# A change to a kernel

A Trainium2 kernel in raw Bass. Each change is traced through the code before it is run; then its result is given, and at the end why.

## The inputs

From the reference program:

~~~python
D_MODEL = 1024
BATCH = 1
SEQ = 512
DEPTH = 2
N_MIXERS = 2
N_GDN_LAYERS = (DEPTH + N_MIXERS - 1) // N_MIXERS
N_MLA_LAYERS = DEPTH // N_MIXERS
GDN_HEADS = 8
GDN_HEAD_DIM = 128
GDN_KEY_DIM = GDN_HEADS * GDN_HEAD_DIM
GDN_VALUE_DIM = GDN_HEADS * GDN_HEAD_DIM
GDN_CONV = 4
GDN_CHUNK = 64
GDN_IN = 2 * GDN_KEY_DIM + 2 * GDN_VALUE_DIM + 2 * GDN_HEADS
MLA_HEADS = 8
MLA_NOPE = 128
MLA_ROPE = 64
MLA_V = 128
MLA_Q_RANK = 384
MLA_KV_RANK = 256
MLA_IN = MLA_Q_RANK + MLA_KV_RANK + MLA_ROPE
ROPE_THETA = 10000.0
Q_BLOCK = 128
D_FF = ((8 * D_MODEL + 3 * 256 - 1) // (3 * 256)) * 256
N_MOD = 6
EPS = 1e-6
CHUNK = 64
MEM_LEN = 256
NEG_INF = -1e30
A_Q_HEADS = 8
A_KV_HEADS = 2
A_HEAD_DIM = 64
A_WINDOW = 128
A_WIN_CHUNKS = A_WINDOW // CHUNK
A_WIDTH = A_Q_HEADS * A_HEAD_DIM
B_HEADS = 4
B_KEY_DIM = 128
B_VAL_DIM = 128
B_WIDTH = B_HEADS * B_VAL_DIM
ROT_BASE = 10000.0
C_WIDTH = D_MODEL
C_CONV = 3
X_HEADS = 4
X_HEAD_DIM = D_MODEL // X_HEADS
ODD_IN = 4 * C_WIDTH
def setup_inputs(seed=0):
    out = dict(first_inputs(seed))
    for name, value in second_inputs(seed + 1).items():
        if name != "x":
            out[name + "_2"] = value
    return out
def setup_inputs(seed=0):
    import zlib
    import numpy as np
    out = dict(_drawn_inputs(seed))
    spreads = {}
    factors = {'gdn_norm_g': 3.212,
     'mla_q_norm_g': 8.0,
     'mla_kv_norm_g': 6.393,
     'e_norm_2': 5.453,
     'e_sink_2': 64.0,
     'o_norm_2': 17.451,
     'o_conv_b_2': 64.0,
     'c_norm_2': 8.0,
     'c_mem_norm_2': 8.0,
     'final_norm_2': 29.912}
    for name, (base, spread) in spreads.items():
        noise = np.random.default_rng([zlib.crc32(name.encode()), seed]).standard_normal(out[name].shape)
        drawn = base * np.exp(spread * noise) if base else spread * noise
        out[name] = __import__('jax').numpy.asarray(drawn.astype(out[name].dtype))
    for name, factor in factors.items():
        out[name] = (out[name] * factor).astype(out[name].dtype)
    return out
~~~

## The kernel

This version passes the check below. Parts that the changes do not touch are left out, as marked.

~~~python
from contextlib import ExitStack, contextmanager
import numpy as np
import concourse.bass as bass
from concourse import mybir
ALU = mybir.AluOpType
ACT = mybir.ActivationFunctionType
AX_X = mybir.AxisListType.X
F32 = mybir.dt.float32
F32R = mybir.dt.float32r
I32 = mybir.dt.int32
P = 128
T = 512
TT = T // P
D = 1024
KD = D // P
FF = 2816
FK = FF // P
PARTS = ((0, 8), (8, 8), (16, 6))
MEM = 256
EPS = 1e-6
NEG = -1e30
# ... lines 22 to 51 stand in the diff
    rot_cos = np.concatenate([np.cos(ang)] * 2, 0)
    rot_sin = np.concatenate([np.sin(ang), -np.sin(ang)], 0)
    wide = [rot_cos, rot_sin]
# ... lines 55 to 61 left out
    cols = np.stack([np.tile(inv_rope, 4),
                     np.tile(np.repeat(np.array([1.0, -1.0], f), 32), 2)], 1).astype(f)
# ... lines 64 to 74 left out
SLAB0, USE0 = {}, {}
_s = _u = 0
for _name, _n in PLAN:
    SLAB0[_name], USE0[_name] = _s, _u
# ... lines 79 to 85 left out
PROB, PT = (8, 9), (10, 11)
VEC_ROWS = P + sum(n for _, n in VEC_B)
TWO_PI = 2 * np.pi
# ... lines 89 to 95 stand in the diff
    def __init__(self, eng, sem):
        self.eng, self.sem, self.base, self.off, self.n = eng, sem, 0, 0, 0
    def __call__(self, ins):
        ins.then_inc(self.sem, 1)
        self.n += 1
        return self.n
    def settle(self, n=None):
        self.eng.wait_ge(self.sem, self.off + self.base + (self.n if n is None else n))
# ... lines 104 to 113 left out
def build(nc, a, out):
    ctx = ExitStack()
    with ctx:
        def sb(name, shape, dt=F32):
            return ctx.enter_context(nc.sbuf_tensor(name, shape, dt))
# ... lines 119 to 131 left out
        adaw = [WIDE[:, 4 * n:4 * n + 4].rearrange("p (r a) t -> p r (a t)", r=ADA_ROWS) for n in range(2)]
        cbc = sb("cbc", [P, D])
        A = sb("A", [P, 18, T])
# ... lines 135 to 143 stand in the diff
        vec = sb("vec", [P, 2 * P])
        at, col = 0, {}
        for group, base in ((VEC_A, 0), (VEC_B, P)):
            at = base
# ... lines 148 to 154 left out
        zeros8, ones8 = sb("zeros8", [P, KD]), sb("ones8", [P, KD])
        cols2 = sb("cols2", [P, 2])
        bc8 = sb("bc8", [P, 3, 8])
# ... lines 158 to 165 stand in the diff
        chunk_decay = sb("chunk_decay", [P, 8])
        banks = [ctx.enter_context(nc.psum_tensor(f"bank{n}", [P, T], F32)) for n in range(8)]
        acc, SS, B3, B4, B5, B6, B7 = banks[:2], banks[2], *banks[3:]
# ... lines 169 to 173 left out
        slab_done = sem("slab_done")
        taken = [sem(f"taken{n}") for n in range(2)]
        ada_loaded = [sem(f"ada_loaded{n}") for n in range(2)]
        ada_summed, c_in = sem("ada_summed"), sem("c_in")
# ... lines 178 to 186 left out
        yt_ready, yh_ready, y_ready = sem("yt_ready"), sem("yh_ready"), sem("y_ready")
# ... lines 188 to 191 left out
        r_vt, r_qk, r_vtok, r_sc, r_scm, r_pv, r_osq, r_oss, r_ors = (
            sem(f"r_{n}") for n in ("vt", "qk", "vtok", "sc", "scm", "pv", "osq", "oss", "ors"))
# ... lines 194 to 207 stand in the diff
        def _(sp):
            def load(s, src, kc, cols=P):
                if s >= 2:
                    sp.wait_ge(w_split, s - 1)
                sp.dma_start(slab_view(stage[s % 2], kc, cols), src).then_inc(w_loaded[s % 2], 16)
            def load_ada(n):
                if n >= 2:
                    sp.wait_ge(ada_summed, n - 1)
                rows = a["ada_t"][n // ADA_LAYER].rearrange("(n r p) k -> n p r k", p=P, r=ADA_ROWS)
                sp.dma_start(adaw[n % 2], rows[n % ADA_LAYER]).then_inc(ada_loaded[n % 2], 16)
# ... lines 218 to 221 left out
            def ffn_loads(f):
                gate, up = by_cols(a["ffn_w_gate"][f]), by_cols(a["ffn_w_up"][f])
                for part, (k0, n) in enumerate(PARTS):
                    s0 = SLAB0[f"f{f}{part}up"]
                    for i in range(n):
# ... lines 227 to 233 stand in the diff
            sp.dma_start(A[:, 16, 0:P], a["vectors"][0:P, :]).then_inc(vec_in, 16)
            sp.dma_start(A[0:VEC_ROWS - P, 17, 0:P], a["vectors"][P:VEC_ROWS, :]).then_inc(vec_in, 16)
            sp.dma_start(A[:, 0:8].rearrange("p (t a) c -> p t (a c)", t=TT),
                         a["x"][0].rearrange("(t p) d -> p t d", p=P)).then_inc(x_in, 16)
            sp.dma_start(cbc[:], a["c"].broadcast_to((P, D))).then_inc(c_in, 16)
# ... lines 239 to 247 left out
            for n in range(2, ADA_HEAD):
                load_ada(n)
            vin = by_cols(win[:, 0:4 * D])
            def head_slabs(i):
# ... lines 252 to 266 stand in the diff
            v = by_cols(w[:, 0:5 * P])
            for j in range(5):
                load(s0 + j, v[j], KD)
# ... lines 270 to 333 left out
        def _(pe):
# ... lines 335 to 338 left out
            def halves(s, kc=KD, cols=P):
                return slab_view(wH[s % WSLOTS], kc, cols), slab_view(wL[s % WSLOTS], kc, cols)
# ... lines 341 to 379 left out
            def turn_over(bank, tiles, width=P):
                for n, tile in enumerate(tiles):
                    mm = pe.transpose(bank[:, n * width:(n + 1) * width], tile, ident)
                return mm
# ... lines 384 to 432 left out
            rows = VEC_ROWS - P
# ... lines 434 to 448 left out
            mm.then_inc(slab_done, 2)
            def gates_of_tokens():
                pe.wait_ge(g["abT"], 1)
                for t in range(TT):
                    mm = pe.transpose(B3[:, 16 * t:16 * t + 16], A[0:16, 12, t * P:(t + 1) * P], ident[0:16, 0:16])
                mm.then_inc(g["ab"], 1)
            def gate_sums():
# ... lines 456 to 551 stand in the diff
            residual("gdn_out", yH, yL, KD, y_ready, 8, 1)
            ffn(0, 2)
# ... lines 554 to 556 left out
            for j in range(5):
                pe.wait_ge(m["sq"], j + 1)
# ... lines 559 to 579 left out
            qn, qr, kn, kr, vt = A[:, 0:2], A[:, 2], A[:, 3:5], A[:, 5], A[:, 6:8].rearrange("p a (b c) -> p (a b) c", c=2 * P)
# ... lines 581 to 645 left out
            for i in range(0, 4):
                pe.wait_ge(m["g"], i + 1)
                def score(u, bank):
                    hh, t = u // TT, u % TT
# ... lines 650 to 656 stand in the diff
                def pv(u):
                    hh, t = u // TT, u % TT
# ... lines 659 to 764 left out
        def _(act):
# ... lines 766 to 768 left out
            def inv_sqrt(ready, count, out, in_, mean, times=1.0, load=True):
                if load:
                    act.preload_act_table_set(LN_EXP)
                act.wait_ge(ready, count)
                own(act.activation(out, in_, ACT.Ln, scale=mean, bias=EPS))
                own.settle()
                return act.activation(out, out, ACT.Exp, scale=-0.5, bias=float(np.log(times)))
# ... lines 776 to 805 left out
            def high_y(n, chunk, src=None):
                if src is None:
                    act.wait_ge(yt_ready, n - YT_SKIP[0] + 1)
                    src = yt[:]
                act.activation(yH[:, chunk, :], src, ACT.Copy).then_inc(yh_ready, 1)
            YT_SKIP = [0]
            def copy_sum(b, s, out, func=ACT.Copy, n=T, wait=slab_done):
                if func == ACT.Silu:
                    act.preload_act_table_set(SILU)
                act.wait_ge(wait, s + 1)
                act.activation(out, acc[b][:, 0:n], func).then_inc(taken[b], 1)
# ... lines 817 to 832 left out
            ab = B3[:, 0:64].rearrange("p (t h) -> p t h", h=16)
# ... lines 834 to 837 left out
            act.wait_ge(g["azb"], 1)
            own(act.activation(tmp8[:, 3], tmp8[:, 2], ACT.Exp, scale=-1.0))
            own.settle()
            act.activation(tmp8[:, 3], tmp8[:, 3], ACT.Ln, bias=1.0).then_inc(g["sp"], 1)
            act.wait_ge(g["gsum"], 1)
            gc = B4[:, 0:32].rearrange("p (t h) -> p t h", h=8)
# ... lines 844 to 899 stand in the diff
            residual("gdn_out", 1)
            norm("ffn0", modT[:, 24:32])
# ... lines 902 to 904 left out
            act.dma_start(A[:, 11].bitcast(I32), a["positions"].broadcast_to((P, T))).then_inc(wide_in, 16)
            act.dma_start(WIDE[:, 2:8], a["wide"].rearrange("p (a c) -> p a c", c=T)).then_inc(wide_in, 16)
# ... lines 907 to 920 left out
            def attend(base, units, scale, widths, sink=None, pt=None, load=False):
                for u in range(units + 1):
                    if u < units:
# ... lines 924 to 928 left out
                        ins = act.activation(A[:, PROB[u % 2], 0:n], (B3, B4)[u % 2][:, 0:n], ACT.Exp, scale=scale,
# ... lines 930 to 1055 left out
        def _(dve):
            own = Own(dve, dve_own)
            for b in range(2):
                dve.sem_inc(taken[b], 1)
            def per_tile(col4):
# ... lines 1061 to 1068 stand in the diff
                for row in rows:
                    at, w = n * ADA_ROWS + row, adaw[n % 2][:, row]
                    ins = dve.tensor_tensor_reduce(out=w, in0=w, in1=cbc[:], scale=1.0, scalar=vec[:, at:at + 1], op0=ALU.mult,
                                                   op1=ALU.add, accum_out=modT[:, at:at + 1])
                if ADA_ROWS - 1 in rows:
                    ins.then_inc(ada_summed, 1)
# ... lines 1075 to 1122 left out
            def low_y(n, chunk, src=None):
                dve.wait_ge(yh_ready, n + 1)
                dve.tensor_tensor(yL[:, chunk, :], yt[:] if src is None else src, yH[:, chunk, :].bitcast(F32),
                                  ALU.subtract).then_inc(y_ready, 1)
                dve.wait_ge(y_ready, n + 1)
            def ffn(f):
                for part, (k0, n) in enumerate(PARTS):
# ... lines 1130 to 1136 stand in the diff
                        dve.tensor_tensor(A[:, 1], acc[1][:], A[:, 0], ALU.mult).then_inc(taken[1], 1)
# ... lines 1138 to 1143 stand in the diff
            own(dve.memset(ones8[:], 1.0))
            dve.wait_ge(turned, 1)
            dve.tensor_copy(vec[:, 0:VEC_ROWS], B3[:, 0:VEC_ROWS]).then_inc(vec_ready, 1)
# ... lines 1147 to 1153 left out
            ab = B3[:, 0:64].rearrange("p (t h) -> p t h", h=16)
            dve.wait_ge(slab_done, 2)
            dve.tensor_copy(A[0:16, 12], B3[0:16, :]).then_inc(g["abT"], 1)
# ... lines 1157 to 1162 left out
            dve.tensor_tensor(tmp8[:, 2], tmp8[:, 1], tmp8[:, 2], ALU.max).then_inc(g["azb"], 1)
# ... lines 1164 to 1176 left out
            dve.tensor_tensor(tok[:, 3], B4[:, 32:64].rearrange("p (t h) -> p t h", h=8), tok[:, 0], ALU.subtract)\
               .then_inc(g["zab"], 2)
            dve.wait_ge(g["gexp"], 2)
            own(dve.tensor_tensor(tok[:, 2], tok[:, 1], tmp8[:, 0], ALU.mult))
# ... lines 1181 to 1277 stand in the diff
            gain_of(2, col["mix1"], 56)
            own(dve.tensor_tensor(gain2, col["final"], col["e_norm"], ALU.mult))
            gain_of(3, col["ffn1"], 80)
            own.settle()
            dve.sem_inc(mod_ready, 2)
# ... lines 1283 to 1484 left out
        scale = 2.0 ** (bits - 1 - np.floor(np.log2(x)))
# ... lines 1486 to 1519 left out
    square, wide, cols = tables()
# ... lines 1521 to 1529 left out
~~~

## The check

Each version is built for the chip and then run in the instruction-level simulator with its race detector on. The run must end, and the outputs must be finite and agree with the reference within bounds. A version can fail by a data race, a semaphore race, a deadlock, NaN or inf, wrong values, a read of memory that it has not written, or a refusal by the build. The simulator fills memory that was never written with NaN and refuses most reads of bytes that still belong to an earlier tile.

## Change 1, to the kernel above

~~~diff
--- before.py
+++ after.py
@@ -22,30 +22,29 @@
 SILU = "silu_and_others"
 LN_EXP = "natural_log_exp_and_others"
 CHUNK = 64
-LEVELS = 6
-TABLES = ["ident", "ones", "upto", "chunk_of", "decay_neg", "strict"] + \
-         [f"level{n}" for n in range(LEVELS)] + ["causal_neg", "band_neg0", "band_neg1", "first_neg1"]
+HALF = 64
+TABLES = ["ident", "ones", "upto", "decay_neg", "strict", "causal_neg", "band_neg0", "band_neg1"]
+HALF_TABLES = ["ident64"] + [f"level{n}" for n in range(6)]
 def tables():
     i = np.arange(P)
     row, col = i[:, None], i[None, :]
-    same = row // CHUNK == col // CHUNK
     t = {
         "ident": row == col,
         "ones": np.ones((P, P)),
-        "upto": same & (row <= col),
-        "chunk_of": same,
-        "decay_neg": np.where(same & (row <= col), 0.0, NEG),
-        "strict": same & (row < col),
+        "upto": row <= col,
+        "decay_neg": np.where(row <= col, 0.0, NEG),
+        "strict": row < col,
         "causal_neg": np.where(col <= row, 0.0, NEG),
         "band_neg0": np.where((row >= CHUNK) & (col < CHUNK), NEG, 0.0),
         "band_neg1": np.where((row < CHUNK) & (col >= CHUNK), NEG, 0.0),
-        "first_neg1": np.where((row < CHUNK) & (col >= CHUNK), NEG, 0.0),
     }
-    for n in range(LEVELS):
+    row, col = i[:, None] % HALF, i[None, 0:HALF]
+    t["ident64"] = row == col
+    for n in range(6):
         s = 1 << n
         below = (row // s == col // s + 1) & (col // s % 2 == 0)
-        t[f"level{n}"] = below.T if n == 0 else below
-    square = np.concatenate([np.asarray(t[name], np.float32) for name in TABLES], 1)
+        t[f"level{n}"] = (col // s == row // s + 1) & (row // s % 2 == 0) if n == 0 else below
+    square = np.concatenate([np.asarray(t[name], np.float32) for name in TABLES + HALF_TABLES], 1)
     f = np.float32
     inv = (f(1.0) / (f(10000.0) ** np.linspace(0.0, 1.0, 64, dtype=f))).astype(f)
     ang = (inv[:, None] * np.arange(T, dtype=f)[None, :]).astype(f).astype(np.float64)
@@ -89,7 +88,8 @@
 ADA_ROWS = 2
 ADA_HEAD = 8
 ADA_LAYER = 6 * D // (ADA_ROWS * P)
-ADA_FFN = 2 * ADA_LAYER - FK
+ADA_FFN = 20
+ADA_EDGE = [ADA_FFN + j * (2 * ADA_LAYER - ADA_FFN) // FK for j in range(FK + 1)]
 WSLOTS = 3
 SLAB = KD * P
 class Own:
@@ -135,9 +135,12 @@
         sq = sb("sq", [P, 2, T])
         tb = sb("tb", [P, 2, T])
         yt = sb("yt", [P, T])
-        vraw, osq, ors, head_out = yt[:], A[:, 7], A[:, 6], A[:, 12]
-        tab = sb("tab", [P, len(TABLES) * P])
+        vraw, osq, ors, head_out = yt[:], A[:, 11], A[:, 10], A[:, 11]
+        tab = sb("tab", [P, len(TABLES) * P + len(HALF_TABLES) * HALF])
         def table(name):
+            if name in HALF_TABLES:
+                at = len(TABLES) * P + HALF_TABLES.index(name) * HALF
+                return tab[:, at:at + HALF]
             n = TABLES.index(name)
             return tab[:, n * P:(n + 1) * P]
         ident, ones = table("ident"), table("ones")
@@ -158,8 +161,8 @@
         cw = sb("cw", [P, 24, 4])
         tok = sb("tok", [P, 5, TT, 8])
         tmp8 = sb("tmp8", [P, 4, TT, 8])
-        hs = sb("hs", [P, 5, TT])
-        cwh = sb("cwh", [P, 3, 4])
+        inv = sb("inv", [P, 2, TT * HALF])
+        Xs, XTs, Ps = inv[:, 0], inv[:, 1], A[:, 12, 0:TT * HALF]
         S = sb("S", [P, 2, P])
         mx, nm, esum, rinv = sb("mx", [P, 2]), sb("nm", [P, 2]), sb("esum", [P, 2]), sb("rinv", [P, 2])
         mss = sb("mss", [P, 4])
@@ -194,14 +197,18 @@
         x_memt, x_memp, x_memhi, x_vp, x_vtok, x_pv = (sem(f"x_{n}") for n in ("memt", "memp", "memhi", "vp", "vtok", "pv"))
         out_done = sem("out_done")
         g = {n: sem("g_" + n) for n in (
-            "abT", "ab", "gates", "gsum", "head", "conv", "silu", "sq", "ss", "rn", "rows", "kb", "dec", "erow", "gram",
-            "xt", "x", "xq", "o_ps", "p_ps", "p", "xp", "wtok", "tok", "wt_ps", "wt", "v_ps", "vn", "s_ps", "s", "osq", "oss",
-            "ors", "qd", "edec", "zab", "azb", "sp", "eb", "gexp")}
+            "abT", "ab", "gates", "gsum", "conv", "silu", "sq", "ss", "rn", "rows", "kb", "qn", "dec", "erow", "gram", "ktr",
+            "vtr", "xt", "x", "xq", "p_ps", "p", "xp", "tok", "v", "wt_ps", "wt", "v_ps", "vn", "s_ps", "s", "o_ps", "osq", "oss",
+            "ors", "gs", "qd", "edec", "zab", "azb", "sp", "eb", "gexp")}
         m = {n: sem("m_" + n) for n in (
             "c", "sq", "ss", "rs", "chi", "clo", "part", "q", "ang", "sin", "kvt", "vtok", "g", "mem")}
         block = ctx.enter_context(nc.Block())
         def slab_view(t, kc, cols=P):
             return t[:, 0:kc * cols].rearrange("p (k c) -> p k c", k=kc)
+        def own_block(t, tile, b):
+            return t[HALF * b:HALF * b + HALF, tile * P + HALF * b:tile * P + HALF * b + HALF]
+        def half_block(t, tile, b):
+            return t[HALF * b:HALF * b + HALF, tile * HALF:(tile + 1) * HALF]
         def by_cols(w, cols=P):
             return w.rearrange("(k p) (n c) -> n p k c", p=P, c=cols)
         @block.sync
@@ -227,7 +234,8 @@
                         load(s0 + i * 2, gate[k0 + i], KD)
                         load(s0 + i * 2 + 1, up[k0 + i], KD)
                         if f == 0:
-                            load_ada(ADA_FFN + k0 + i)
+                            for group in range(ADA_EDGE[k0 + i], ADA_EDGE[k0 + i + 1]):
+                                load_ada(group)
                     residual_loads(f"f{f}{part}down", a["ffn_w_down"][f][k0 * P:(k0 + n) * P, :], n)
             sp.dma_start(tab[:], a["square"]).then_inc(small_in, 16)
             sp.dma_start(cols2[:], a["cols"]).then_inc(small_in, 16)
@@ -252,15 +260,13 @@
                 for j in range(4):
                     load(SLAB0["gdn"] + i * 4 + j, vin[i + 8 * j], KD)
             def head_ada(i):
-                for j in range(2):
-                    load_ada(ADA_HEAD + i * 2 + j)
+                for n in range(ADA_HEAD + (3 * i + 1) // 2, ADA_HEAD + (3 * i + 4) // 2):
+                    load_ada(n)
             head_slabs(0)
             for i in range(0, 7):
                 head_ada(i)
                 head_slabs(i + 1)
             head_ada(7)
-            for n in range(ADA_LAYER, ADA_FFN):
-                load_ada(n)
             residual_loads("gdn_out", a["gdn_w_out"][0], KD)
             ffn_loads(0)
             s0, w = SLAB0["mla_in"], a["mla_w_in"][0]
@@ -456,96 +462,115 @@
                 pe.wait_ge(g["gates"], 1)
                 gflat = tok[:, 4].rearrange("p t h -> p (t h)")
                 pe.matmul(B4[:, 0:32], table("upto"), gflat, start=True, stop=True)
-                pe.matmul(B4[:, 32:64], table("chunk_of"), gflat, start=True, stop=True).then_inc(g["gsum"], 1)
-            q, k_, v, gs, E, dec, attn, LT, X, XT, ktok, wT, Pm, vn = (A[:, n] for n in range(14))
+                pe.matmul(B4[:, 32:64], ones, gflat, start=True, stop=True).then_inc(g["gsum"], 1)
+            q, k_, v, gs, E, dec, attn, LT, kdec, XT, ktok, wT, Pm, vn = (A[:, n] for n in range(14))
             def head_sums(i, chunks):
                 for pair in range(2):
                     pair_chunks(SLAB0["gdn"] + i * 4 + 2 * pair, USE0["gdn"] // 2 + i * 2 + pair,
                                 [c - 2 * KD * pair for c in chunks if c // (2 * KD) == pair])
             def head_squares(i):
-                for j, bank in enumerate((B3, B4)):
+                for j, bank in enumerate((B3, B7)):
                     pe.wait_ge(g["sq"], i * 2 + j + 1)
                     pe.matmul(bank[:], ones, sq[:, j, :], start=True, stop=True).then_inc(g["ss"], 1)
+            def head_rows(i):
+                if i:
+                    pe.wait_ge(g["s"], i * 3)
+                for t in range(TT):
+                    pe.matmul(SS[:, t * P:(t + 1) * P], tok[:, 4, t, i:i + 1].broadcast_to((P, P)), table("upto"), start=True, stop=True)
+                for t in range(TT):
+                    mm = pe.matmul(B5[:, t * P:(t + 1) * P], tok[:, 1, t, i:i + 1].broadcast_to((P, P)), ident, start=True, stop=True)
+                mm.then_inc(g["rows"], 1)
             def head(i, ahead):
                 def fill(*chunks):
                     if ahead:
                         head_sums(i + 1, range(*chunks))
-                fill(0, 7)
-                pe.wait_ge(g["head"], i + 1)
+                def blocks(bank, lhs, left, rhs, right, bs=(0, 1)):
+                    for t in range(TT):
+                        for b in bs:
+                            mm = pe.matmul(half_block(bank, t, b), left(lhs, t, b), right(rhs, t, b), start=True, stop=True)
+                    return mm
+                def on_ident(rhs, t, b):
+                    return rhs[HALF * b:HALF * b + HALF, HALF * b:HALF * b + HALF]
+                fill(0, 5)
+                pe.wait_ge(g["kb"], i + 1)
                 for t in range(TT):
-                    pe.matmul(B6[:, t * P:(t + 1) * P], hs[:, 4, t:t + 1].broadcast_to((P, P)), table("upto"), start=True, stop=True)
+                    c = slice(t * P, (t + 1) * P)
+                    mm = pe.matmul(B3[:, c], k_[:, c], Pm[:, c], start=True, stop=True)
+                mm.then_inc(g["gram"], 1)
+                fill(5, 7)
+                pe.wait_ge(g["qn"], i + 1)
+                if i:
+                    pe.wait_ge(g["ors"], i)
                 for t in range(TT):
-                    mm = pe.matmul(B5[:, t * P:(t + 1) * P], hs[:, 1, t:t + 1].broadcast_to((P, P)), ident, start=True, stop=True)
-                mm.then_inc(g["rows"], 1)
-                fill(7, 9)
-                pe.wait_ge(g["kb"], i + 1)
-                for bank, rhs in ((B3, Pm), (B4, q)):
-                    for t in range(TT):
-                        c = slice(t * P, (t + 1) * P)
-                        mm = pe.matmul(bank[:, c], k_[:, c], rhs[:, c], start=True, stop=True)
-                    mm.then_inc(g["gram"], 1)
-                pe.wait_ge(g["erow"], i + 1)
-                turn_over(B6, [vraw[:, t * P:(t + 1) * P] for t in range(TT)])
-                turn_over(B7, [k_[:, t * P:(t + 1) * P] for t in range(TT)]).then_inc(g["wtok"], 1)
-                fill(9, 10)
-                pe.wait_ge(g["xt"], i * LEVELS + 1)
-                turn_over(B5, [XT[:, t * P:(t + 1) * P] for t in range(TT)]).then_inc(g["xp"], 1)
-                fill(10, 12)
-                for n in range(1, LEVELS):
-                    pe.wait_ge(g["x"], i * (LEVELS - 1) + n)
-                    for t in range(TT):
-                        c = slice(t * P, (t + 1) * P)
-                        mm = pe.matmul(B3[:, c], LT[:, c], X[:, c], start=True, stop=True)
-                    mm.then_inc(g["p_ps"], 1)
-                    fill(10 + 2 * n, 12 + 2 * n)
-                    pe.wait_ge(g["p"], i * (LEVELS - 1) + n)
-                    if n < LEVELS - 1:
-                        for t in range(TT):
-                            c = slice(t * P, (t + 1) * P)
-                            mm = pe.matmul(B4[:, c], XT[:, c], Pm[:, c], start=True, stop=True)
-                        mm.then_inc(g["xq"], 1)
-                    for t in range(TT):
-                        c = slice(t * P, (t + 1) * P)
-                        mm = pe.matmul(B5[:, c], Pm[:, c], XT[:, c], start=True, stop=True)
-                    mm.then_inc(g["xp"], 1)
-                fill(10 + 2 * LEVELS, 3 * KD)
+                    c = slice(t * P, (t + 1) * P)
+                    mm = pe.matmul(B4[:, c], k_[:, c], q[:, c], start=True, stop=True)
+                mm.then_inc(g["gram"], 1)
+                turn_over(B7, [k_[:, t * P:(t + 1) * P] for t in range(TT)]).then_inc(g["ktr"], 1)
+                fill(7, 8)
+                pe.wait_ge(g["xt"], i * 7 + 1)
+                blocks(B5, XTs, half_block, ident, on_ident).then_inc(g["xp"], 1)
+                fill(8, 10)
+                for n in range(1, 6):
+                    pe.wait_ge(g["x"], i * 6 + n)
+                    blocks(B3, LT, own_block, Xs, half_block).then_inc(g["p_ps"], 1)
+                    fill(8 + 2 * n, 10 + 2 * n)
+                    if n == 2:
+                        if i:
+                            pe.wait_ge(yt_ready, i)
+                        turn_over(B6, [vraw[:, t * P:(t + 1) * P] for t in range(TT)]).then_inc(g["vtr"], 1)
+                    pe.wait_ge(g["p"], i * 6 + n)
+                    pe.wait_ge(g["xt"], i * 7 + n)
+                    blocks(B4, XTs, half_block, Ps, half_block, (0, 1) if n < 5 else (0,)).then_inc(g["xq"], 1)
+                    blocks(B5, Ps, half_block, XTs, half_block).then_inc(g["xp"], 1)
+                pe.wait_ge(g["x"], i * 6 + 6)
+                for t in range(TT):
+                    mm = pe.matmul(half_block(B3, t, 1), LT[0:HALF, t * P + HALF:(t + 1) * P], half_block(Xs, t, 0), start=True, stop=True)
+                mm.then_inc(g["p_ps"], 1)
+                fill(20, 22)
+                pe.wait_ge(g["p"], i * 6 + 6)
+                pe.wait_ge(g["xt"], i * 7 + 6)
+                for t in range(TT):
+                    mm = pe.matmul(half_block(B5, t, 0), half_block(Ps, t, 1), own_block(XT, t, 1), start=True, stop=True)
+                mm.then_inc(g["xp"], 1)
+                fill(22, 24)
                 pe.wait_ge(g["tok"], i + 1)
-                pe.wait_ge(g["xt"], i * LEVELS + LEVELS)
+                pe.wait_ge(g["xt"], i * 7 + 7)
                 for t in range(TT):
                     c = slice(t * P, (t + 1) * P)
                     mm = pe.matmul(B3[:, c], ktok[:, c], XT[:, c], start=True, stop=True)
                 mm.then_inc(g["wt_ps"], 1)
-                pe.wait_ge(g["wt"], i + 1)
-                for c in range(8):
-                    t, r = c // 2, 64 * (c % 2)
-                    rows, tile = slice(r, r + 64), slice(t * P, (t + 1) * P)
-                    ch = slice(64 * c, 64 * c + 64)
-                    mm = pe.matmul(B4[rows, tile], XT[:, ch], v[:, tile], start=True, stop=c == 0)
-                    if c:
-                        pe.wait_ge(g["s"], i * 7 + c)
-                        mm = pe.matmul(B4[rows, tile], wT[:, ch], S[:, c % 2, :], start=False, stop=True)
+                pe.wait_ge(g["v"], i + 1)
+                pe.wait_ge(g["qd"], i + 1)
+                for t in range(TT):
+                    c = slice(t * P, (t + 1) * P)
+                    mm = pe.matmul(B4[:, c], XT[:, c], v[:, c], start=True, stop=t == 0)
+                    if t:
+                        pe.wait_ge(g["wt"], i + 1)
+                        pe.wait_ge(g["s"], i * 3 + t)
+                        mm = pe.matmul(B4[:, c], wT[:, c], S[:, t % 2, :], start=False, stop=True)
                     mm.then_inc(g["v_ps"], 1)
-                    if c:
-                        pe.matmul(B6[:, ch], S[:, c % 2, :], E[:, ch], start=True, stop=False)
-                    else:
-                        pe.wait_ge(g["qd"], i + 1)
-                    fill(3 * KD + c, 3 * KD + c + 1)
-                    pe.wait_ge(g["vn"], i * 8 + c + 1)
-                    if c < 7:
-                        s4 = slice((c % 4) * P, (c % 4 + 1) * P)
-                        pe.matmul(B5[:, s4], X[rows, tile], vn[rows, tile], start=True, stop=True).then_inc(g["s_ps"], 1)
-                    mm = pe.matmul(B6[:, ch], vn[rows, tile], attn[rows, ch], start=c == 0, stop=True)
+                    if t:
+                        pe.matmul(B6[:, c], S[:, t % 2, :], E[:, c], start=True, stop=False)
+                    fill(24 + t, 25 + t)
+                    pe.wait_ge(g["vn"], i * 4 + t + 1)
+                    if t < TT - 1:
+                        pe.matmul(B5[:, c], kdec[:, c], vn[:, c], start=True, stop=True).then_inc(g["s_ps"], 1)
+                    mm = pe.matmul(B6[:, c], vn[:, c], attn[:, c], start=t == 0, stop=True)
                 mm.then_inc(g["o_ps"], 1)
                 if ahead:
                     head_squares(i + 1)
+                    head_rows(i + 1)
+                fill(28, 30)
                 pe.wait_ge(g["osq"], i + 1)
-                pe.matmul(B7[:], ones, osq, start=True, stop=True).then_inc(g["oss"], 1)
+                pe.matmul(B4[:], ones, osq, start=True, stop=True).then_inc(g["oss"], 1)
+                fill(30, 32)
             head_sums(0, range(KD))
             gates_of_tokens()
             head_sums(0, range(KD, 2 * KD))
             gate_sums()
             head_sums(0, range(2 * KD, 4 * KD))
             head_squares(0)
+            head_rows(0)
             for i in range(0, 7):
                 head(i, True)
             head(7, False)
@@ -650,7 +675,7 @@
                     half, c = slice(64 * hh, 64 * hh + 64), slice(t * P, (t + 1) * P)
                     if t == 0:
                         pe.matmul(bank[:, 0:P], A[half, 6, c], A[half, 13, c], start=True, stop=False)
-                        return pe.matmul(bank[:, 0:P], ident, table("first_neg1"), start=False, stop=True)
+                        return pe.matmul(bank[:, 0:P], ident, table("band_neg1"), start=False, stop=True)
                     pe.matmul(bank[:, 0:2 * P], A[half, 6, c], A[half, 13, (t - 1) * P:(t + 1) * P], start=True, stop=False)
                     n = TABLES.index("band_neg0")
                     return pe.matmul(bank[:, 0:2 * P], ident, tab[:, n * P:(n + 2) * P], start=False, stop=True)
@@ -844,56 +869,76 @@
             act.activation(tmp8[:, 0], gc, ACT.Exp).then_inc(g["gexp"], 1)
             act.wait_ge(g["zab"], 2)
             act.activation(tok[:, 3], tok[:, 3], ACT.Exp).then_inc(g["gexp"], 1)
-            q, k_, v, gs, E, dec, attn, LT, X, XT, ktok, wT, Pm, vn = (A[:, n] for n in range(14))
+            q, k_, v, gs, E, dec, attn, LT, kdec, XT, ktok, wT, Pm, vn = (A[:, n] for n in range(14))
             pads = A[:, 14:18].rearrange("p a c -> p (a c)")[:, 0:3 * 516].rearrange("p (n c) -> p n c", n=3)
-            def head_sums(i):
-                for j in range(3):
-                    copy_sum(j % 2, SLAB0["gdn"] + i * 4 + j, pads[:, j, 3:3 + T])
+            def head_sum(i, j):
+                row, b = (q, k_, vraw)[j], j % 2
+                act.wait_ge(slab_done, SLAB0["gdn"] + i * 4 + j + 1)
+                act.activation(pads[:, j, 3:3 + T], acc[b][:], ACT.Copy)
+                if i:
+                    act.wait_ge(*((g["qd"], i), (g["ktr"], i), (g["vtr"], i))[j])
+                act.activation(row, acc[b][:], ACT.Copy, scale=cw[:, j * 8 + i, 3:4]).then_inc(taken[b], 1)
             def head_silu(i, j):
                 row = (q, k_, vraw)[j]
                 act.wait_ge(g["conv"], i * 3 + j + 1)
                 act.activation(row, row, ACT.Silu).then_inc(g["silu"], 1)
-            def head_squares(i):
-                for j, row in enumerate((q, k_)):
-                    act.wait_ge(g["silu"], i * 3 + j + 1)
-                    act.activation(sq[:, j, :], row, ACT.Square).then_inc(g["sq"], 1)
+            def head_square(i, j):
+                act.wait_ge(g["silu"], i * 3 + 2 - j)
+                act.activation(sq[:, j, :], (k_, q)[j], ACT.Square).then_inc(g["sq"], 1)
             def head_rnorms(i):
-                for j, (bank, times) in enumerate(((B3, P ** -0.5), (B4, 1.0))):
+                for j, (bank, times) in enumerate(((B3, 1.0), (B7, P ** -0.5))):
                     inv_sqrt(g["ss"], i * 2 + j + 1, tb[:, j, :], bank[:], 1.0, times, load=j == 0).then_inc(g["rn"], 1)
-            def head(i, ahead):
+            def head_gate(i):
+                copy_sum(1, SLAB0["gdn"] + i * 4 + 3, gs)
+            def head_start(i):
+                head_rnorms(i)
                 act.wait_ge(g["dec"], i + 1)
                 act.activation(dec, dec, ACT.Exp).then_inc(g["edec"], 1)
-                act.activation(E, B6[:], ACT.Exp).then_inc(g["erow"], 1)
+                act.activation(E, SS[:], ACT.Exp).then_inc(g["erow"], 1)
+            def head_end(i, load):
+                inv_sqrt(g["oss"], i + 1, ors, B4[:], 1.0 / P, load=load).then_inc(g["ors"], 1)
+                act.wait_ge(yt_ready, i + 1)
+                high_y(i, i, head_out)
+            def head(i, ahead):
                 if ahead:
-                    head_sums(i + 1)
+                    head_sum(i + 1, 0)
+                    head_sum(i + 1, 1)
+                act.preload_act_table_set(SILU)
+                act.wait_ge(taken[1], USE0["gdn"] // 2 + i * 2 + 3)
+                act.activation(gs, gs, ACT.Silu).then_inc(g["gs"], 1)
+                if ahead:
+                    head_silu(i + 1, 0)
                 act.wait_ge(g["wt_ps"], i + 1)
                 act.activation(wT, B3[:], ACT.Copy, scale=-1.0).then_inc(g["wt"], 1)
-                if ahead:
-                    act.preload_act_table_set(SILU)
-                for c in range(8):
-                    rows, tile = slice(64 * (c % 2), 64 * (c % 2) + 64), slice(c // 2 * P, (c // 2 + 1) * P)
-                    act.wait_ge(g["v_ps"], i * 8 + c + 1)
-                    act.activation(vn[rows, tile], B4[rows, tile], ACT.Copy).then_inc(g["vn"], 1)
-                    if ahead and c in (3, 5, 7):
-                        head_silu(i + 1, (c - 3) // 2)
-                if ahead:
-                    head_squares(i + 1)
+                for t in range(TT):
+                    c = slice(t * P, (t + 1) * P)
+                    act.wait_ge(g["v_ps"], i * 4 + t + 1)
+                    act.activation(vn[:, c], B4[:, c], ACT.Copy).then_inc(g["vn"], 1)
+                    if ahead:
+                        if t == 0:
+                            head_sum(i + 1, 2)
+                            head_silu(i + 1, 1)
+                        elif t == 1:
+                            head_square(i + 1, 0)
+                        elif t == 2:
+                            head_square(i + 1, 1)
                 act.wait_ge(g["o_ps"], i + 1)
                 act.activation(osq, B6[:], ACT.Square).then_inc(g["osq"], 1)
                 if ahead:
-                    head_rnorms(i + 1)
-                inv_sqrt(g["oss"], i + 1, ors, B7[:], 1.0 / P, load=not ahead).then_inc(g["ors"], 1)
-                act.wait_ge(yt_ready, i + 1)
-                high_y(i, i, head_out)
+                    head_silu(i + 1, 2)
+                    head_start(i + 1)
+                head_end(i, not ahead)
                 if ahead:
-                    copy_sum(1, SLAB0["gdn"] + (i + 1) * 4 + 3, gs, ACT.Silu)
-                    act.preload_act_table_set(LN_EXP)
-            head_sums(0)
-            copy_sum(1, SLAB0["gdn"] + 3, gs, ACT.Silu)
+                    head_gate(i + 1)
+            for j in range(3):
+                head_sum(0, j)
+            head_gate(0)
+            act.preload_act_table_set(SILU)
             for j in range(3):
                 head_silu(0, j)
-            head_squares(0)
-            head_rnorms(0)
+            for j in range(2):
+                head_square(0, j)
+            head_start(0)
             for i in range(0, 7):
                 head(i, True)
             head(7, False)
@@ -1061,8 +1106,8 @@
                 return col4.unsqueeze(2).broadcast_to((P, TT, P))
             def tiles(t):
                 return t.rearrange("p (t c) -> p t c", c=P)
-            def on_tiles(t):
-                return t.unsqueeze(1).broadcast_to((P, TT, P))
+            def on_tiles(t, width=P):
+                return t.unsqueeze(1).broadcast_to((P, TT, width))
             def ada_sum(n, rows=range(ADA_ROWS)):
                 if 0 in rows:
                     dve.wait_ge(ada_loaded[n % 2], (n // 2 + 1) * 16)
@@ -1130,7 +1175,8 @@
                     s0, u0 = SLAB0[f"f{f}{part}up"], USE0[f"f{f}{part}up"] // 2
                     for i in range(n):
                         if f == 0:
-                            ada_sum(ADA_FFN + k0 + i)
+                            for group in range(ADA_EDGE[k0 + i], ADA_EDGE[k0 + i + 1]):
+                                ada_sum(group)
                         done = FK * f + k0 + i + 1
                         dve.wait_ge(taken[0], u0 + i + 2)
                         dve.wait_ge(slab_done, s0 + i * 2 + 2)
@@ -1138,6 +1184,8 @@
                         dve.wait_ge(sil_ready, done)
                         dve.tensor_tensor(uL[:, i, :], A[:, 1], uH[:, i, :].bitcast(F32), ALU.subtract).then_inc(u_ready, 1)
                         dve.wait_ge(u_ready, done)
+                    if part == 0:
+                        dve.wait_ge(ada_summed, ADA_LAYER * (1 + f))
                     last = ((2 + 2 * f,) + ((gain2, "e", True) if f else ())) if part == 2 else ()
                     residual(f"f{f}{part}down", modT[:, 48 * f + 40:48 * f + 48], *last)
             own(dve.memset(zeros8[:], 0.0))
@@ -1181,97 +1229,140 @@
             pads = A[:, 14:18].rearrange("p a c -> p (a c)")[:, 0:3 * 516].rearrange("p (n c) -> p n c", n=3)
             own(dve.memset(pads[:, :, 0:3], 0.0))
             own.settle()
-            q, k_, v, gs, E, dec, attn, LT, X, XT, ktok, wT, Pm, vn = (A[:, n] for n in range(14))
+            q, k_, v, gs, E, dec, attn, LT, kdec, XT, ktok, wT, Pm, vn = (A[:, n] for n in range(14))
             gl = chunk_decay
-            def head_taps(i):
-                own.settle()
-                own(dve.tensor_copy(cwh[:], cw[:].rearrange("p (j h) c -> p j h c", j=3)[:, :, i, :]))
+            def halves(t):
+                return t.rearrange("p (t c) -> p t c", c=HALF)
+            own(dve.memset(tiles(XT)[HALF:P, :, 0:HALF], 0.0))
+            own.settle()
             def conv(i, j, taps):
                 row = (q, k_, vraw)[j]
-                if 3 in taps:
+                if 2 in taps:
                     dve.wait_ge(taken[j % 2], USE0["gdn"] // 2 + i * 2 + j // 2 + 2)
                 for tap in taps:
                     own.settle()
-                    if tap == 3:
-                        ins = dve.tensor_scalar(row, pads[:, j, 3:3 + T], cwh[:, j, 3:4], None, ALU.mult)
-                    else:
-                        ins = dve.scalar_tensor_tensor(out=row, in0=pads[:, j, tap:tap + T], scalar=cwh[:, j, tap:tap + 1],
-                                                       in1=row, op0=ALU.mult, op1=ALU.add)
+                    ins = dve.scalar_tensor_tensor(out=row, in0=pads[:, j, tap:tap + T], scalar=cw[:, j * 8 + i, tap:tap + 1],
+                                                   in1=row, op0=ALU.mult, op1=ALU.add)
                     own(ins) if tap else ins.then_inc(g["conv"], 1)
-            def head(i, ahead):
-                dve.tensor_copy(hs[:], tok[:, :, :, i]).then_inc(g["head"], 1)
-                dve.wait_ge(g["rn"], i * 2 + 2)
-                own(dve.tensor_tensor(q, q, tb[:, 0, :], ALU.mult))
-                own(dve.tensor_tensor(k_, k_, tb[:, 1, :], ALU.mult))
+            def head_start(i):
                 dve.wait_ge(g["rows"], i + 1)
+                for t in range(TT):
+                    c = slice(t * P, (t + 1) * P)
+                    ins = dve.scalar_tensor_tensor(out=dec[:, c], in0=SS[:, c], scalar=tok[:, 0, t, i:i + 1], in1=table("decay_neg"),
+                                                   op0=ALU.subtract, op1=ALU.add)
+                ins.then_inc(g["dec"], 1)
+                dve.wait_ge(g["rn"], i * 2 + 1)
+                own(dve.tensor_tensor(k_, k_, tb[:, 0, :], ALU.mult))
                 own.settle()
                 dve.tensor_tensor(Pm, B5[:], k_, ALU.mult).then_inc(g["kb"], 1)
-                dve.wait_ge(g["head"], i + 1)
-                for t in range(TT):
-                    c = slice(t * P, (t + 1) * P)
-                    ins = dve.scalar_tensor_tensor(out=dec[:, c], in0=B6[:, c], scalar=hs[:, 0, t:t + 1], in1=table("decay_neg"),
-                                                   op0=ALU.subtract, op1=ALU.add)
-                ins.then_inc(g["dec"], 1)
+                dve.wait_ge(g["rn"], i * 2 + 2)
+                dve.tensor_tensor(q, q, tb[:, 1, :], ALU.mult).then_inc(g["qn"], 1)
+            def head_end(i):
+                dve.wait_ge(g["ors"], i + 1)
+                dve.wait_ge(g["gs"], i + 1)
+                own(dve.scalar_tensor_tensor(out=vn, in0=B6[:], scalar=col["gdn_norm"], in1=ors, op0=ALU.mult, op1=ALU.mult))
+                own.settle()
+                dve.tensor_tensor(head_out, vn, gs, ALU.mult).then_inc(yt_ready, 1)
+            def ada_rows(i):
+                for r in range(3 * i, 3 * i + 3):
+                    ada_sum(ADA_HEAD + r // 2, (r % 2,))
+            def head(i, ahead):
                 dve.wait_ge(g["edec"], i + 1)
-                dve.wait_ge(g["gram"], i * 2 + 2)
+                dve.wait_ge(g["gram"], i * 2 + 1)
                 own(dve.tensor_tensor(LT, B3[:], dec, ALU.mult))
                 own.settle()
-                own(dve.tensor_tensor(tiles(Pm), tiles(LT), on_tiles(table("level0")), ALU.mult))
+                for b in range(2):
+                    r = slice(HALF * b, HALF * b + HALF)
+                    own(dve.tensor_tensor(halves(XTs)[r], tiles(LT)[r, :, r], on_tiles(table("level0"), HALF)[r], ALU.mult))
                 own.settle()
-                dve.tensor_tensor(tiles(XT), on_tiles(ident), tiles(Pm), ALU.subtract).then_inc(g["xt"], 1)
+                dve.tensor_tensor(halves(XTs), on_tiles(table("ident64"), HALF), halves(XTs), ALU.subtract).then_inc(g["xt"], 1)
                 own(dve.tensor_tensor(tiles(LT), tiles(LT), on_tiles(table("strict")), ALU.mult))
+                dve.wait_ge(g["erow"], i + 1)
+                own(dve.tensor_copy(gl[:, 0:TT], tiles(E)[:, :, P - 1]))
+                if i:
+                    head_end(i - 1)
+                own.settle()
+                dve.wait_ge(g["xp"], i * 7 + 1)
+                dve.tensor_copy(Xs, B5[:, 0:TT * HALF]).then_inc(g["x"], 1)
+                dve.wait_ge(g["gram"], i * 2 + 2)
                 own(dve.tensor_tensor(attn, B4[:], dec, ALU.mult))
+                if i:
+                    low_y(i - 1, i - 1, head_out)
+                dve.wait_ge(g["qn"], i + 1)
                 own.settle()
-                dve.wait_ge(g["xp"], i * LEVELS + 1)
-                dve.tensor_copy(X, B5[:]).then_inc(g["x"], 1)
-                for n in range(1, LEVELS):
+                def kv_scaled(out, bank, n):
+                    return dve.tensor_tensor(tiles(out), tiles(bank[:]), per_tile(tok[:, n, :, i]), ALU.mult)
+                def between(n):
                     if n == 1:
-                        dve.wait_ge(g["wtok"], i + 1)
-                        dve.tensor_tensor(tiles(v), tiles(B6[:]), per_tile(hs[:, 1, :]), ALU.mult)
-                        dve.tensor_tensor(tiles(ktok), tiles(B7[:]), per_tile(hs[:, 2, :]), ALU.mult).then_inc(g["tok"], 1)
-                    dve.wait_ge(g["p_ps"], i * (LEVELS - 1) + n)
-                    dve.tensor_tensor(tiles(Pm), tiles(B3[:]), on_tiles(table(f"level{n}")), ALU.mult).then_inc(g["p"], 1)
-                    if n < LEVELS - 1:
-                        j = (n - 1) // 2
-                        ada_sum(ADA_HEAD + i * 2 + j, ((n - 1) % 2,))
-                        dve.wait_ge(g["xq"], i * (LEVELS - 2) + n)
-                        dve.tensor_tensor(X, X, B4[:], ALU.subtract).then_inc(g["x"], 1)
-                    dve.wait_ge(g["xp"], i * LEVELS + n + 1)
-                    dve.tensor_tensor(XT, XT, B5[:], ALU.subtract).then_inc(g["xt"], 1)
-                own(dve.tensor_tensor(tiles(X), tiles(B7[:]), per_tile(hs[:, 3, :]), ALU.mult))
-                dve.wait_ge(g["erow"], i + 1)
-                own(dve.tensor_copy(gl[:], E.rearrange("p (c t) -> p c t", t=CHUNK)[:, :, CHUNK - 1]))
+                        dve.wait_ge(g["ktr"], i + 1)
+                        kv_scaled(ktok, B7, 2).then_inc(g["tok"], 1)
+                    elif n == 2:
+                        dve.tensor_tensor(E, E, q, ALU.mult).then_inc(g["qd"], 1)
+                    elif n == 3:
+                        dve.wait_ge(g["vtr"], i + 1)
+                        kv_scaled(v, B6, 1).then_inc(g["v"], 1)
+                    elif n == 4 and ahead:
+                        conv(i + 1, 0, (2, 1))
+                    elif n == 5 and ahead:
+                        conv(i + 1, 1, (2,))
+                def below(n):
+                    if n == 1:
+                        own(kv_scaled(kdec, B7, 3))
+                    elif n == 4 and ahead:
+                        conv(i + 1, 0, (0,))
+                    elif n == 5 and ahead:
+                        conv(i + 1, 1, (1,))
+                for n in range(1, 6):
+                    dve.wait_ge(g["p_ps"], i * 6 + n)
+                    dve.tensor_tensor(halves(Ps), halves(B3[:, 0:TT * HALF]), on_tiles(table(f"level{n}"), HALF), ALU.mult)\
+                       .then_inc(g["p"], 1)
+                    between(n)
+                    rows = slice(0, P if n < 5 else HALF)
+                    dve.wait_ge(g["x"], i * 6 + n)
+                    dve.wait_ge(g["xq"], i * 5 + n)
+                    dve.tensor_tensor(Xs[rows], Xs[rows], B4[rows, 0:TT * HALF], ALU.subtract).then_inc(g["x"], 1)
+                    dve.wait_ge(g["xt"], i * 7 + n)
+                    dve.wait_ge(g["xp"], i * 7 + n + 1)
+                    if n < 5:
+                        dve.tensor_tensor(XTs, XTs, B5[:, 0:TT * HALF], ALU.subtract).then_inc(g["xt"], 1)
+                    else:
+                        for b in range(2):
+                            r = slice(HALF * b, HALF * b + HALF)
+                            ins = own(dve.tensor_tensor(tiles(XT)[r, :, r], halves(XTs)[r], halves(B5[:, 0:TT * HALF])[r], ALU.subtract))
+                        own.settle()
+                        dve.sem_inc(g["xt"], 1)
+                    below(n)
+                dve.wait_ge(g["p_ps"], i * 6 + 6)
+                dve.tensor_copy(Ps[HALF:P], B3[HALF:P, 0:TT * HALF]).then_inc(g["p"], 1)
+                if ahead:
+                    conv(i + 1, 1, (0,))
+                dve.wait_ge(g["xp"], i * 7 + 7)
+                dve.tensor_scalar(tiles(XT)[0:HALF, :, HALF:P], halves(B5[0:HALF, 0:TT * HALF]), -1.0, None, ALU.mult).then_inc(g["xt"], 1)
                 own.settle()
-                dve.tensor_tensor(E, E, q, ALU.mult).then_inc(g["qd"], 1)
+                for t in range(TT - 1):
+                    c = slice(t * P, (t + 1) * P)
+                    dve.wait_ge(g["s_ps"], i * 3 + t + 1)
+                    if t == 0:
+                        ins = dve.tensor_copy(S[:, 1, :], B5[:, c])
+                    else:
+                        dve.wait_ge(g["s"], i * 3 + t)
+                        ins = dve.scalar_tensor_tensor(out=S[:, (t + 1) % 2, :], in0=S[:, t % 2, :], scalar=gl[:, t:t + 1],
+                                                       in1=B5[:, c], op0=ALU.mult, op1=ALU.add)
+                    ins.then_inc(g["s"], 1)
+                    if ahead:
+                        conv(i + 1, 2, (2 - t,))
+                ada_rows(i)
                 if ahead:
-                    dve.wait_ge(g["qd"], i + 1)
-                    head_taps(i + 1)
-                for c in range(7):
-                    s4 = slice((c % 4) * P, (c % 4 + 1) * P)
-                    dve.wait_ge(g["s_ps"], i * 7 + c + 1)
-                    if c == 0:
-                        ins = dve.tensor_copy(S[:, 1, :], B5[:, s4])
-                    else:
-                        dve.wait_ge(g["s"], i * 7 + c)
-                        ins = dve.scalar_tensor_tensor(out=S[:, (c + 1) % 2, :], in0=S[:, c % 2, :], scalar=gl[:, c:c + 1],
-                                                       in1=B5[:, s4], op0=ALU.mult, op1=ALU.add)
-                    ins.then_inc(g["s"], 1)
-                    if ahead and c < 6:
-                        conv(i + 1, c // 2, (1, 0) if c % 2 else (3, 2))
-                dve.wait_ge(g["ors"], i + 1)
-                own(dve.scalar_tensor_tensor(out=LT, in0=B6[:], scalar=col["gdn_norm"], in1=ors, op0=ALU.mult, op1=ALU.mult))
-                own.settle()
-                dve.tensor_tensor(head_out, LT, gs, ALU.mult).then_inc(yt_ready, 1)
-                low_y(i, i, head_out)
-            head_taps(0)
+                    head_start(i + 1)
             for j in range(3):
-                conv(0, j, (3, 2, 1, 0))
+                conv(0, j, (2, 1, 0))
+            head_start(0)
             for i in range(0, 7):
                 head(i, True)
             head(7, False)
+            head_end(7)
+            low_y(7, 7, head_out)
             gain_of(1, col["ffn0"], 32)
-            for n in range(ADA_LAYER, ADA_FFN):
-                ada_sum(n)
             residual("gdn_out", modT[:, 16:24], 1)
             norm("ffn0", gainA[:, 1], modT[:, 24:32])
             ffn(0)
~~~

### Trace

**Step 1. The diff in order.**
- Tables: 8 of 128 columns, 7 of 64 (`ident64`, `level0..5`). `upto`, `decay_neg`, `strict` now cover whole 128-token tiles.
- `ADA_FFN` = 20, with `ADA_EDGE` spreading 28 groups over 22 FFN tiles.
- `osq` and `head_out` = A11 (also `wT`), `ors` = A10 (also `ktok`). New `inv` holds `Xs`, `XTs`; `Ps` is in A12 (`Pm`). `hs`, `cwh` are gone.
- Semaphores: `head`, `wtok` out; `qn`, `ktr`, `vtr`, `v`, `gs` in.
- SP: `head_ada` loads 12 groups over 8 heads.
- PE: `head_rows` into SS and B5, squares into B3 and B7, 64-wide inverse blocks, a join step, four 128-token recurrence steps, `oss` in B4.
- Window attention: `band_neg1` replaces `first_neg1`.
- ACT: tap 3 by scaled Copy, deferred gate Silu, new order.
- DVE: conv in pieces, `head_end(i-1)` inside `head(i)`, `ada_rows`, an `ada_summed` wait in FFN.

**Step 2. Space and tables.** `tab` goes from 2048 to 8·128+7·64 = 1472 floats (−2304 B), `inv` adds 2048 B, and `hs` with `cwh` gives back 128 B. The net is −384 B. `band_neg0` and `band_neg1` remain adjacent at indices 6 and 7; the removed `first_neg1` has the same formula as `band_neg1`.

**Step 3. Is the algebra right?** `LT` has rows s, columns t, upper. `level0` is upper and gives `XTs = I − L0ᵀ`. B3 = `LT`ᵀ·`Xs` = L·X, masked below; B4 = X·P and B5 = Pᵀ·Xᵀ. After n=5 each 64 block is inverted. The join takes `LT[0:64, 64:128]`ᵀ·X11 = L21·X11 into B3 rows 64..127, then B5 rows 0..63 = P21ᵀ·X22ᵀ, negated into XT12: this is (−X22·L21·X11)ᵀ. XT21 is zero from the one memset, and no printed line in the heads writes it again. At n=5 only `Xs` rows 0..63 are updated, and only these are read. Whole-tile `ones` gives the chunk total, and `gl` at column P−1 matches `scalar=gl[:, t:t+1]`.

**Step 4. Counts per head.** `x`: 1+5 = 6. `p`, `p_ps`: 5+1 = 6. `xq`: 5. `xt`: 1+5+1 = 7. `xp`: 1+5+1 = 7. `s`, `s_ps`: 3. `v_ps`, `vn`: 4. Each matches its multiplier. At i=1, n=1 PE waits x≥7, met by the copy of head 1. The `dve.sem_inc(g["xt"], 1)` follows `own.settle()`, and DVE had already waited for the preceding `xt` count.

**Step 5. Array tiles and accumulation.** Half-block operands share start partitions 0 or 64, and outputs start at 0 or 64. Do the two row tiles collide in one bank? They write different quadrants; the Trainium skill's PSUM page places the measured collision on one bank × quadrant. The join writes B3 rows 64..127 from row tile 0 only after `x` i·6+6, so the row-tile-64 writes have ended. B4 and B6 each have one open group at a time between start and accumulation.

**Step 6. Bank reuse.**
- B3: the squares for i+1 come after PE waited `wt`. Gram waits `kb`, behind `rn` 1.
- B7: `kdec` is read before DVE's later `v` and `s` increments; PE's next B7 write follows these.
- B4: gram 2 waits `ors` i. `oss` follows `vn`.
- B5 and SS: `head_rows` waits `s` i·3. DVE reads SS for `dec` before ACT, which waits `dec`.
- B6: the v turn waits `yt_ready` i, so Square and `head_end` have read it. The recurrence waits `v`.

**Step 7. Shared rows.** A11: `wT` is read before `o_ps`; `osq` is written after; `head_out` is written after `ors`; the next `wT` needs `wt_ps`, behind DVE's `low_y`. A10: `head_end(i-1)` reads `ors`, and its `own.settle()` waits for that read before `between(1)` writes `ktok`. A12: `Ps` overwrites `Pm` after `gram` i·2+1. `vn` is free once `ors` arrives. `E` is rewritten after `o_ps`.

**Step 8. Conv rows.** For head 1, ACT's q waits `qd`≥1, k waits `ktr`≥1, v waits `vtr`≥1, covering their readers. Pads of head 0 were released by `conv` before Silu. DVE's taps wait `taken`: base + i·2 + j//2 + 2, which includes DVE's initial 1. For `gs`, base + i·2 + 3 includes the gate copy; the extra `head_sum(i+1,1)` increment is later on the same ACT queue.

Who orders `cw` for ACT's new read? Its writer is left out. ACT has passed `gexp`-era gates and a slab, but no printed wait names `cw`. The `Copy` with a column scale fits `scale * in`; the ScalarE page allows per-partition pointers.

**Step 9. Does head 0 read `tok` too early?** `head_rows(0)` lost `g["head"]`, but follows `sq`≥2. That comes after ACT Silu, after DVE convs, after all the gate arithmetic on both engines.

**Step 10. Deadlock over fills.** Slab 0 ends at `fill(7,8)`, slab 1 at n=3. `fill(16,18)` at n=4 needs ACT's q copy, waiting for slab 0 and for `qd` from DVE n=2. DVE's k taps at n=5 need slab 1, done at n=3. ACT then waits `conv`, given at n=4. Slab 2 ends at `fill(22,24)`, ahead of vn 0 and `head_sum(i+1,2)`. DVE's v tap at t=0 waits for that copy, which does not need the second `s`. Slab 1 needs `head_gate(i)` behind `yt_ready` i; DVE gives it before waiting `xp`, issued by PE before `fill(8,10)`. No cycle closes.

**Step 11. Modulation.** Head groups: 8,9; 10; 11,12; 13; 14,15; 16; 17,18; 19. Head i needs up to 8+(3i+2)//2: exactly the last loaded. Loading 10 waits `ada_summed` 9, given by `ada_rows(0)`. `head_slabs(3)` stands behind 12, which needs 11 sums: `ada_rows(1)` finishes 10. After heads 20 groups fill modT 0..39, enough for gdn_out and ffn0. FFN part 0 ends at edge 20+8·28//22 = 30 ≥ 24, so the new wait is met; for f=1, 48 is reached. `gain_of(1)` reads columns 32..39 after `low_y(7)` waited a later DVE completion.

**Step 12. Activation tables.** `head_start` loads LN_EXP, and `head_end` with `load=False` follows it. Head 7 has SILU loaded for the gate, and reloads with `load=True`.

**Step 13. Forecast.** No fault was followed to failure. The riskiest new access is `head_out` in A11 across `osq`, `wT` and the deferred `low_y`; `dve.wait_ge(g["ors"], i + 1)` and ACT's wait for `wt_ps` close it. The residual risk is ACT's read of `cw` and hidden uses of B7 and A9 before head 0. The version is expected to pass.

Verdict before the run: it passes the check (chance of passing: 77 in 100).

### Result

The version passed the check. It also gave the right result on a Trainium2 chip.

## Why change 1 passed

A near version failed with a data race:

~~~text
PsumBankConflict: PSUM bank conflict (core 0): Activation READ(bank2) and the earlier DVE READ(bank2) both use PSUM bank 2, partitions 0-31, and nothing orders them: the earlier instruction is DVE instruction #78 and engine Activation is only synchronized with DVE instructions through #74.
[cut]
~~~

From that version to this one:

~~~diff
--- before.py
+++ after.py
@@ -893,8 +893,7 @@
             def head_start(i):
                 head_rnorms(i)
-                act.wait_ge(g["rows"], i + 1)
-                act.activation(E, SS[:], ACT.Exp).then_inc(g["erow"], 1)
                 act.wait_ge(g["dec"], i + 1)
                 act.activation(dec, dec, ACT.Exp).then_inc(g["edec"], 1)
+                act.activation(E, SS[:], ACT.Exp).then_inc(g["erow"], 1)
             def head_end(i, load):
                 inv_sqrt(g["oss"], i + 1, ors, B4[:], 1.0 / P, load=load).then_inc(g["ors"], 1)
~~~

The most fragile place is bank 2, which now holds the cumulative-gate rows. PE fills `SS` in `head_rows`, and two engines then read it. DVE does so in four `scalar_tensor_tensor` calls with `in0=SS[:, c]`, and ACT in `act.activation(E, SS[:], ACT.Exp)`. Neither writes the bank. The PSUM page still forbids the overlap: two different engines on one bank and quadrant collide, reads against reads included.

In this version `act.wait_ge(g["dec"], i + 1)` stands before both Exp activations. The last of the four DVE reads carries `ins.then_inc(g["dec"], 1)`, so ACT reads `SS` only after DVE has finished with it. The passing kernel before the change had the same protection: ACT waited on `dec` before it read `B6`.

The near version read `SS` after waiting only on `rows`, which orders ACT after PE but not after DVE. Its message names an Activation read and DVE instruction #78 reading bank 2, with ACT synchronized only through #74. That DVE instruction is likely one of the `dec` reads. Moving the `E` activation below the `dec` wait, and dropping the `rows` wait that this makes redundant, is the whole difference.

The next `head_rows` cannot overwrite `SS` early. It waits for `s`, and DVE passed its `erow` wait before giving those increments.

The trace in hindsight. Step 6 decided it: "DVE reads SS for `dec` before ACT, which waits `dec`". That is the order whose absence the near run reports, though the trace gave it half a line and ranked A11 as riskier. The recounts hold: −384 B net, 12 head groups, edge 30 after FFN part 0, and a count of 5, 6 or 7 per head for the inverse semaphores (5 for `xq`). Step 8 left the writer of `cw` unseen, and step 13 left hidden uses of `B7` and A9 open. The simulator pass shows no fault from these in this build, and the chip run gave the right result. The trace did not settle them from printed lines.

To carry over. When a change moves a value to another PSUM bank or reorders its readers, list every engine that reads the bank and check that a semaphore orders each pair. Two reads by different engines on one bank and quadrant need ordering too.
